# A change to a kernel

A Trainium2 kernel in Tile. Each change is traced through the code before it is run; then its result is given, and at the end why.

## The inputs

From the reference program:

~~~python
D_MODEL = 2048
BATCH = 1
SEQ = 256
DEPTH = 2
N_MIXERS = 2
N_CONV_LAYERS = (DEPTH + 1) // 2
N_SB_LAYERS = DEPTH // 2
N_HEADS = 16
HEAD_DIM = D_MODEL // N_HEADS
CONV_WIDTH = 31
FFN_CONV_WIDTH = 3
D_FF = 5632
BLOCK_Q = 128
RMS_EPS = 1e-6
LN_EPS = 1e-5
kernel_name = "hybrid_conformer_stickbreaking_convffn_adaln"
_drawn_inputs = setup_inputs
def setup_inputs(seed: int = 0) -> dict:
    key = jax.random.key(seed)
    ks = jax.random.split(key, 24)
    D, F = D_MODEL, D_FF
    nrm = jax.random.normal
    f32 = jnp.float32
    return {
        'x': nrm(ks[0], (BATCH, SEQ, D), f32),
        'c': nrm(ks[1], (BATCH, D), f32),
        'mix_norm_g': 1.0 + 0.01 * nrm(ks[2], (DEPTH, D), f32),
        'mix_mod_w': nrm(ks[3], (DEPTH, D, 3 * D), f32) * (0.5 * D ** -0.5),
        'mix_mod_b': 0.01 * nrm(ks[4], (DEPTH, 3 * D), f32),
        'cv_pw1_w': nrm(ks[5], (N_CONV_LAYERS, D, 2 * D), f32) * D ** -0.5,
        'cv_pw1_b': 0.01 * nrm(ks[6], (N_CONV_LAYERS, 2 * D), f32),
        'cv_dw_w': nrm(ks[7], (N_CONV_LAYERS, CONV_WIDTH, D), f32) * CONV_WIDTH ** -0.5,
        'cv_dw_b': 0.01 * nrm(ks[8], (N_CONV_LAYERS, D), f32),
        'cv_ln_g': 1.0 + 0.01 * nrm(ks[9], (N_CONV_LAYERS, D), f32),
        'cv_ln_b': 0.01 * nrm(ks[10], (N_CONV_LAYERS, D), f32),
        'cv_pw2_w': nrm(ks[11], (N_CONV_LAYERS, D, D), f32) * D ** -0.5,
        'cv_pw2_b': 0.01 * nrm(ks[12], (N_CONV_LAYERS, D), f32),
        'sb_qkv_w': nrm(ks[13], (N_SB_LAYERS, D, 3 * D), f32) * D ** -0.5,
        'sb_o_w': nrm(ks[14], (N_SB_LAYERS, D, D), f32) * D ** -0.5,
        'ffn_norm_g': 1.0 + 0.01 * nrm(ks[15], (DEPTH, D), f32),
        'ffn_mod_w': nrm(ks[16], (DEPTH, D, 3 * D), f32) * (0.5 * D ** -0.5),
        'ffn_mod_b': 0.01 * nrm(ks[17], (DEPTH, 3 * D), f32),
        'ffn_up_w': nrm(ks[18], (DEPTH, D, 2 * F), f32) * D ** -0.5,
        'ffn_dw_w': nrm(ks[19], (DEPTH, FFN_CONV_WIDTH, 2 * F), f32) * FFN_CONV_WIDTH ** -0.5,
        'ffn_dw_b': 0.01 * nrm(ks[20], (DEPTH, 2 * F), f32),
        'ffn_down_w': nrm(ks[21], (DEPTH, F, D), f32) * F ** -0.5,
        'final_norm_g': 1.0 + 0.01 * nrm(ks[22], (D,), f32),
    }
def setup_inputs(seed=0):
    import zlib
    import numpy as np
    out = dict(_drawn_inputs(seed))
    spreads = {}
    factors = {'mix_norm_g': 8.0,
     'mix_mod_b': 5.209,
     'cv_pw1_b': 8.0,
     'cv_dw_b': 8.0,
     'cv_ln_g': 8.0,
     'cv_ln_b': 21.606,
     'cv_pw2_b': 8.0,
     'ffn_norm_g': 8.0,
     'ffn_mod_b': 5.09,
     'ffn_dw_b': 8.0,
     'final_norm_g': 32.481}
    for name, (base, spread) in spreads.items():
        noise = np.random.default_rng([zlib.crc32(name.encode()), seed]).standard_normal(out[name].shape)
        drawn = base * np.exp(spread * noise) if base else spread * noise
        out[name] = __import__('jax').numpy.asarray(drawn.astype(out[name].dtype))
    for name, factor in factors.items():
        out[name] = (out[name] * factor).astype(out[name].dtype)
    return out
~~~

## The kernel

This version passes the check below. Parts that the changes do not touch are left out, as marked.

~~~python
import math
from contextlib import ExitStack
import numpy as np
import concourse.bass as bass
import concourse.tile as tile
from concourse import mybir
from concourse._compat import with_exitstack
F32 = mybir.dt.float32
F32R = mybir.dt.float32r
AF = mybir.ActivationFunctionType
ALU = mybir.AluOpType
PSUM = bass.MemoryType.PSUM
P = 128
PB = 8
PW = PB * P
RMS_EPS = 1e-6
LN_EPS = 1e-5
FIRST = 4
STAGGER = 2
POOL_TAPS = 11
PRODUCTS = 16
SKEW = {"z": (1, 1), "g0": (1, 1), "g1": (7, 3), "o": (3, 7)}
HEAD = 16
UBUFS = 9
M0 = 8
MORE_ROWS = 4
ROWS = 2
ROWS_AT = {**{c: (11,) for c in (1, 2, 3, 4, 5, 6, 8, 9, 10, 12)}, 14: (1, 4, 8, 12, 16), 15: (1, 4, 8, 12, 16), 16: (2, 6)}
ROWS_TAIL = 4
RATES = {"pw2": (0.9, 0.0), "up": (0.25, 0.25), "down": (0.4, 0.0), "qk": (0.3, 0.0), "v": (0.3, 0.0),
         "o": (0.3, 0.0), "up00a": (0.0, 0.0), "qk0a": (0.0, 0.0)}
PRIORITY = 100
def plan(nbs, kts, first, stagger=4):
    seq = []
    if first > 1:
        head, nbs = nbs[:first], nbs[first:]
        s = min(stagger, len(kts) // 2)
        seq += [(n, k) for k in kts[:len(kts) - s] for n in head]
        seq += [(n, k) for n in head for k in kts[len(kts) - s:]]
    return seq + [(n, k) for n in nbs for k in kts]
class Cfg:
    def __init__(self, D, T, H, F, CW, FW):
        self.D, self.T, self.H, self.F, self.CW, self.FW = D, T, H, F, CW, FW
        KD = self.KD = D // P
        KF = self.KF = F // P
        self.GH = 4
        self.rows0 = min(ROWS, KD // 4)
        def columns(items):
            cols, n = {}, 0
            for name, k in items:
                cols[name] = (n, n + k)
                n += k
            return cols, n
# ... lines 54 to 69 left out
        self.halves = [list(range(KF // 2)), list(range(KF // 2, KF))]
# ... lines 71 to 80 left out
        GH = self.GH
# ... lines 82 to 88 left out
        self.plans = pl
# ... lines 90 to 95 left out
def hybrid_trunk(ctx: ExitStack, tc: tile.TileContext, cfg: Cfg, io: dict):
    nc = tc.nc
    D, T, H = cfg.D, cfg.T, cfg.H
    KD, KF, CW, FW = cfg.KD, cfg.KF, cfg.CW, cfg.FW
    NT = T // P
    SC = 1.0 / math.sqrt(D // H)
    const = ctx.enter_context(tc.tile_pool(name="const", bufs=1))
    xpool = ctx.enter_context(tc.tile_pool(name="xpool", bufs=1))
    hpool = ctx.enter_context(tc.tile_pool(name="hpool", bufs=1))
    raw_pool = ctx.enter_context(tc.tile_pool(name="raw", bufs=6))
    w_pool = ctx.enter_context(tc.tile_pool(name="wsplit", bufs=4))
    tmp = ctx.enter_context(tc.tile_pool(name="tmp", bufs=2))
    mpool = ctx.enter_context(tc.tile_pool(name="mpool", bufs=3))
    acc = ctx.enter_context(tc.tile_pool(name="acc", bufs=5, space=PSUM))
    aux = ctx.enter_context(tc.tile_pool(name="aux", bufs=1, space=PSUM))
    def psum_acc():
        return acc.tile([P, 512], F32, name="ps")
    def psum_a():
        return aux.tile([P, 512], F32, name="auxa")
    def psum_b():
        return aux.tile([P, 512], F32, name="auxb", bufs=2)
    def t256(name="t", bufs=6):
        return tmp.tile([P, T], F32, name=name, bufs=bufs)
    xall = xpool.tile([P, KD * T], F32, name="x")
    xs = [xall[:, k * T:(k + 1) * T] for k in range(KD)]
    csr = const.tile([P, D], F32, name="csr")
    par = const.tile([P, cfg.ncols], F32, name="par")
    cst = const.tile([P, P + 16], F32, name="cst")
    tri = cst[:, 0:P]
    sel = cst[:, P:P + 16]
    ones_d = const.tile([P, P], F32, name="ones_d")
    nc.vector.memset(ones_d, 1.0 / D)
    ones = const.tile([P, P], F32, name="ones")
    nc.vector.memset(ones, 1.0)
    eps_r = const.tile([P, 1], F32, name="eps_r")
    nc.vector.memset(eps_r, RMS_EPS)
    eps_l = const.tile([P, 1], F32, name="eps_l")
    nc.vector.memset(eps_l, LN_EPS)
    one_c = const.tile([P, 1], F32, name="one_c")
    nc.vector.memset(one_c, 1.0)
    cpar = {}
    def pc(name, i0=0, n=None):
        if name in cfg.ccols:
            t, (a, b) = cpar["t"], cfg.ccols[name]
        else:
            t, (a, b) = par, cfg.cols[name]
        return t[:, a:b] if n is None else t[:, a + i0:a + i0 + n]
    side = []
    fill = []
    pace = {"rate": 0.0, "credit": 0.0, "side": 0.0, "steps": 0.0, "heads": 2}
    def advance(gens, k):
        for g in list(gens[:k]):
            if next(g, "end") == "end":
                gens.remove(g)
# ... lines 150 to 158 left out
    def in_order(n0):
        last = {}
        for ins in list(nc.cur_bb.bb.instructions)[n0:]:
            if ins.engine in last:
                tc.add_manual_dep(ins, last[ins.engine].name,
                                  mybir.DependencyInfo(mybir.DependencyClass.NoSync, mybir.DependencyReason.DATA),
                                  reason="in_order")
            if ins.engine in (nc.tensor.engine, nc.vector.engine, nc.scalar.engine, nc.gpsimd.engine):
                last[ins.engine] = ins
    def drain(gens):
        while gens:
            advance(gens, 1)
    stream = [(name, i) for name in cfg.order for i in range(-(-len(cfg.plans[name]) // PB))]
    raws, parts = [], []
    look = {"at": 0, "load": 1, "split": 1}
    def load(src, dst):
        tc.keep_in_program_order(nc.sync.dma_start(dst, src))
    def load_next():
        name, i = stream[len(raws)]
        blocks = cfg.plans[name][i * PB:(i + 1) * PB]
        n = len(blocks) * P
        v = raw_pool.tile([P, PW], F32, name="raw")
        load(io["w_" + name][i, :, :n], v[:, :n])
        raws.append((blocks, v, n))
    def split_next():
        blocks, v, n = raws[len(parts)]
        if stream[len(parts)][0] == "pw1":
            parts.append((blocks, v, None))
            return
        wh = w_pool.tile([P, PW], F32R, name="wh")
        wl = w_pool.tile([P, PW], F32R, name="wl")
        nc.scalar.copy(wh[:, :n], v[:, :n])
        nc.vector.tensor_tensor(wl[:, :n], v[:, :n], wh[:, :n].bitcast(F32), op=ALU.subtract)
        parts.append((blocks, wh, wl))
    def pieces(name):
        for i in range(-(-len(cfg.plans[name]) // PB)):
            at = look["at"]
            assert stream[at] == (name, i)
            look["at"] += 1
            while len(raws) < min(len(stream), at + 1 + look["load"]):
                load_next()
            while len(parts) < min(len(stream), at + 1 + look["split"]):
                split_next()
            yield parts[at]
    def set_rate(name):
        for stem, rate in RATES.items():
            if name.startswith(stem):
                pace["rate"], pace["credit"] = rate
    def gemm(name, xh, xl, done, after=None, width=None, halves=0):
        set_rate(name)
        left, ps, paired = {}, {}, []
        for nb, _ in cfg.plans[name]:
            left[nb] = left.get(nb, 0) + 1
        for blocks, wh, wl in pieces(name):
            for b, (nb, kt) in enumerate(blocks):
                first = nb not in ps
                if first and len(ps) < halves:
                    first = not paired
                    bank = psum_acc() if first else paired.pop()
                    ps[nb] = bank[:, 0:T] if first else bank[:, T:2 * T]
                    if first:
                        paired.append(bank)
                elif first:
                    ps[nb] = psum_acc()[:, :width or T]
                o = ps[nb]
                left[nb] -= 1
                c = slice(b * P, (b + 1) * P)
                nc.tensor.matmul(o, wh[:, c], xh[kt], start=first, stop=False, skip_group_check=halves > 0)
                nc.tensor.matmul(o, wh[:, c], xl[kt], start=False, stop=False, skip_group_check=halves > 0)
                nc.tensor.matmul(o, wl[:, c], xh[kt], start=False, stop=left[nb] == 0, skip_group_check=halves > 0)
                if left[nb] == 0:
                    with tc.high_priority(offset=PRIORITY):
                        done(nb, ps[nb])
            (after or tick)()
    modv = {m: const.tile([P, 3 * KD], F32, name=f"v_{m}") for m in ("mix0", "ffn0", "mix1", "ffn1")}
    mt_at = {"mix0": list(range(2 * KD)), "ffn0": list(range(4 * cfg.rows0, KD)) + list(range(2 * KD, 3 * KD))}
    mr_at = {"mix0": list(range(2 * KD // 4, 3 * KD // 4)),
             "ffn0": list(range(cfg.rows0)) + list(range(KD // 4, 2 * KD // 4))}
    bname = {"mix0": "mix_b0", "ffn0": "ffn_b0", "mix1": "mix_b1", "ffn1": "ffn_b1"}
    gname = {"mix0": "mix_g0", "ffn0": "ffn_g0", "mix1": "mix_g1", "ffn1": "ffn_g1"}
    macc = const.tile([P, 3 * KD], F32, name="macc")
    moda, have = {}, set()
    def mod_load(m, nb):
        v = mpool.tile([P, D], F32, name="mraw")
        load(io["mt_" + m][mt_at[m].index(nb) if m in mt_at else nb], v)
        return v
    def mod_reduce(m, nb, v):
        nc.vector.tensor_tensor_reduce(out=v, in0=v, in1=csr, scale=1.0, scalar=0.0, op0=ALU.mult, op1=ALU.add,
                                       accum_out=macc[:, nb:nb + 1])
    def mod_sum(m, nb, n):
        nc.vector.tensor_tensor(modv[m][:, nb:nb + n], macc[:, nb:nb + n], pc(bname[m], nb, n), op=ALU.add)
    def mod_scale(m, k0, n):
        if m not in moda:
            moda[m] = const.tile([P, KD], F32, name="a_" + m)
        nc.vector.scalar_tensor_tensor(moda[m][:, k0:k0 + n], modv[m][:, KD + k0:KD + k0 + n], 1.0,
                                       pc(gname[m], k0, n), op0=ALU.add, op1=ALU.mult)
    def mod_part(m, part, first=0):
        ahead = []
        for nb in range(part * KD + first, (part + 1) * KD):
            ahead.append((nb, mod_load(m, nb)))
            if len(ahead) > 1:
                mod_reduce(m, *ahead.pop(0))
            yield
        mod_reduce(m, *ahead.pop(0))
        mod_sum(m, part * KD + first, KD - first)
        if part == 1:
            mod_scale(m, 0, KD)
        have.add((m, part))
        yield
    def need(m, *parts):
        while not all((m, p) in have for p in parts):
            advance(fill, 1)
    def gate(m, nb):
        return modv[m][:, 2 * KD + nb:2 * KD + nb + 1]
    def h_tiles(i):
        return [hpool.tile([P, T + 2], F32R, name=f"{n}{i}") for n in ("hh", "hl")]
    def skewed(pool, kind, low, name):
        return pool.tile([P, T + 8 * SKEW[kind][low]], F32R, name=name)[:, :T]
    def split_act(t, hh, hl, bias=None):
        if bias is None:
            nc.scalar.copy(hh, t)
            nc.vector.tensor_tensor(hl, t, hh.bitcast(F32), op=ALU.subtract)
        else:
            nc.scalar.activation(hh, t, AF.Identity, bias=bias)
            nc.vector.scalar_tensor_tensor(hl, t, bias, hh.bitcast(F32), op0=ALU.add, op1=ALU.subtract)
    class Rms:
        def __init__(self):
            self.n = 0
            self.sum = tmp.tile([P, T], F32, name="sumsq", bufs=1)
        def add(self, x, engine=nc.gpsimd):
            sq = self.sum if self.n == 0 else t256()
            nc.scalar.activation(sq, x, AF.Square)
            self.n += 1
            self.last = sq
            if 1 < self.n < KD:
                engine.tensor_tensor(self.sum, self.sum, sq, op=ALU.add)
        def rstd(self):
            ps = psum_b()
            nc.tensor.matmul(ps[:, :T], ones_d, self.sum, start=True, stop=False)
            nc.tensor.matmul(ps[:, :T], ones_d, self.last, start=False, stop=True)
            return rstd_of(ps, eps_r)
    def act_tables(name):
        tc.keep_in_program_order(nc.scalar.preload_act_table_set(name))
    def rstd_of(ps, eps):
        std = t256()
        nc.scalar.activation(std, ps[:, :T], AF.Sqrt, bias=eps)
        rs = tmp.tile([P, T], F32, name="rstd", bufs=1)
        nc.vector.reciprocal(rs, std)
        return rs
    def modulate_tile(m, kt, rs, pool=False):
        t = t256()
        hh, hl = [v[:, :T] for v in h_tiles(kt)]
# ... lines 311 to 319 left out
    class Entry:
        def __init__(self, m):
            self.m, self.rms, self.raw, self.h = m, Rms(), {}, {}
            self.rs, self.shifted = None, 0
        def add(self, kt):
            need(self.m, 1)
            self.rms.add(xs[kt])
            a = moda[self.m][:, kt:kt + 1]
            hh, hl = h_tiles(kt)
            nc.scalar.activation(hh[:, :T], xs[kt], AF.Copy, scale=a)
            nc.vector.scalar_tensor_tensor(hl[:, :T], xs[kt], a, hh[:, :T].bitcast(F32), op0=ALU.mult, op1=ALU.subtract)
            self.raw[kt] = hh, hl
            if (self.m, 0) in have:
                self.shift()
        def shift(self):
            for kt in range(self.shifted, len(self.raw)):
                hh, hl = self.raw[kt]
                b = modv[self.m][:, kt:kt + 2]
                nc.scalar.copy(hh[:, T:], b)
                nc.vector.tensor_tensor(hl[:, T:], b, hh[:, T:].bitcast(F32), op=ALU.subtract)
            self.shifted = len(self.raw)
        def product(self, name, done, table=None):
            need(self.m, 0)
            self.shift()
            n, state = len(cfg.plans[name]), {"i": 0}
            def after():
                state["i"] += 1
                i = state["i"]
                if i >= max(1, min(2, n // PB - 1)) and self.rs is None:
                    self.rs = self.rms.rstd()
                    if table:
                        act_tables(table)
                if self.rs is not None:
                    free = KD if i * PB >= n else min(i * PB // FIRST, max(0, KD - STAGGER))
                    with tc.high_priority(offset=0):
                        for kt in range(len(self.h), free):
                            self.h[kt] = modulate_tile(self.m, kt, self.rs, pool=kt % 8 < 5)
                tick()
            def scaled(nb, ps):
                b = tmp.tile([P, 2], F32, name="bcol", bufs=4)
                t = t256()
                nc.vector.tensor_copy(b, ps[:, T:T + 2])
                nc.vector.tensor_tensor(t, ps[:, :T], self.rs, op=ALU.mult)
                nc.scalar.activation(t, t, AF.Identity, bias=b[:, 0:1])
                done(nb, t)
            gemm(name, [self.raw[k][0] for k in range(KD)], [self.raw[k][1] for k in range(KD)], scaled, after=after,
                 width=T + 2)
            return [self.h[k][0] for k in range(KD)], [self.h[k][1] for k in range(KD)]
    with ExitStack() as cv:
        cpool = cv.enter_context(tc.tile_pool(name="conv", bufs=1))
        early = ExitStack()
        cpool2 = early.enter_context(tc.tile_pool(name="conv2", bufs=1))
        cpar["t"] = cpool.tile([P, cfg.nccols], F32, name="cpar")
        crow = mpool.tile([P, D], F32, name="mraw")
# ... lines 374 to 378 left out
        for kt in range(KD):
# ... lines 380 to 384 left out
        rs = rms.rstd()
        cs = cpool.tile([P, KD], F32, name="cs")
        nc.scalar.activation(cs, pc("c"), AF.Silu)
        hot = cpool.tile([P, KD, 63], F32, name="hot")
        nc.vector.memset(hot, 0.0)
        nc.vector.tensor_copy(hot[:, :, 31:32], cs.unsqueeze(2))
        def gate_done():
            nc.vector.tensor_tensor(gb, modv["mix0"][:, 2 * KD:3 * KD], pc("pw2_b"), op=ALU.mult)
            have.add(("mix0", 2))
        def scale_done():
            mod_scale("ffn0", 0, KD)
            have.add(("ffn0", 1))
        rows_of = [("mix0", 2 * KD // 4, KD // 4, gate_done), ("ffn0", KD // 4, KD // 4, scale_done),
                   ("ffn0", 0, cfg.rows0, lambda: None)]
        row_chunks = [(m, c0 + i, k0) for m, c0, n, _ in rows_of for i in range(n) for k0 in range(0, KD, 4)]
        row_tiles, nrow = [], {"n": 0, "near": sum(map(len, ROWS_AT.values())) + ROWS_TAIL}
        def load_rows(most=2):
            while row_chunks and most:
                n = nrow["n"]
                near = n < nrow["near"]
                more = near and n % (3 + MORE_ROWS) >= 3
                if len(row_tiles) >= 3 + MORE_ROWS or sum(not t[1] for t in row_tiles) >= 3 and not more:
                    break
                m, c, k0 = row_chunks.pop(0)
                v = (cpool2.tile([P, 4 * 512], F32, name="mrow", bufs=MORE_ROWS) if more else
                     mpool.tile([P, 4 * 512], F32, name="mraw"))
                load(io["mr_" + m][mr_at[m].index(c), :, k0 * 512:(k0 + 4) * 512], v)
                row_tiles.append((v, more))
                nrow["n"] += 1
                most -= 1
        def mod_rows():
            later = []
            for m, c0, n, done in rows_of:
                ps = psum_a() if n else None
                for i in range(n):
                    for k0 in range(0, KD, 4):
                        v = row_tiles.pop(0)[0]
                        first, last = i == 0 and k0 == 0, i == n - 1 and k0 + 4 >= KD
                        for g in range(4):
                            nc.tensor.matmul(ps[32 * g:32 * g + 32, :], hot[:, k0 + g, 31 - i:63 - i],
                                             v[:, g * 512:(g + 1) * 512], start=first, stop=last,
                                             tile_position=(0, 32 * g))
                        load_rows()
                        if later:
                            later.pop(0)()
                        if last:
                            rows = cpool.tile([P, 512], F32, name="rows")
                            nc.scalar.copy(rows, ps)
                        yield
                if n:
                    ps2 = psum_acc()
                    def turn(rows=rows, n=n, ps2=ps2):
                        for b in range(4):
                            nc.tensor.matmul(ps2[:, b * n:(b + 1) * n], rows[:, b * P:(b + 1) * P], sel[:, :n],
                                             start=True, stop=True)
                    def bias(m=m, c0=c0, n=n, ps2=ps2, done=done):
                        o = modv[m][:, c0 * 4:(c0 + n) * 4].rearrange("p (c b) -> p b c", b=4)
                        v = pc(bname[m], c0 * 4, n * 4).rearrange("p (c b) -> p b c", b=4)
                        nc.vector.tensor_tensor(o, ps2[:, :4 * n].rearrange("p (b c) -> p b c", b=4), v, op=ALU.add)
                        done()
                    later += [turn, bias]
            while later:
                later.pop(0)()
                yield
        def mods0():
            yield from mod_rows()
            if cfg.rows0 * 4 < KD:
                yield from mod_part("ffn0", 0, 4 * cfg.rows0)
            have.add(("ffn0", 0))
        gb = cpool.tile([P, KD], F32, name="gb")
        ready = {"k": 0}
        ys = [cpool.tile([P, T], F32, name=f"y{j}") for j in range(KD)]
        for kt in range(KD):
            nc.gpsimd.tensor_tensor(ys[kt], xs[kt], rs, op=ALU.mult)
        htiles = [h_tiles(kt) for kt in range(KD)]
        hf = [v[0][:, :T].bitcast(F32) for v in htiles]
        spare = [v[1] for v in htiles]
        act_tables("sigmoid_and_others")
        def start_tile():
            kt = ready["k"]
            if kt == KD:
                return
            for nb in (KD + kt, kt):
                mod_reduce("mix0", nb, mod_load("mix0", nb))
                mod_sum("mix0", nb, 1)
            mod_scale("mix0", kt, 1)
            nc.scalar.activation(hf[kt], ys[kt], AF.Identity, bias=modv["mix0"][:, kt:kt + 1],
                                 scale=moda["mix0"][:, kt:kt + 1])
            ready["k"] += 1
        PADW = CW - 1
        us = [cpool2.tile([P, PADW + T], F32, name=f"u{i}") for i in range(UBUFS)]
        for u in us:
            nc.gpsimd.memset(u[:, :PADW], 0.0)
        m1 = cpool2.tile([P, T], F32, name="m1")
        dm = cpool.tile([P, T], F32, name="dm")
        banks, left = {}, {}
        homes = [psum_b, psum_acc, psum_b, psum_a] + [psum_acc] * 4
        def pw1_piece(piece):
            blocks, w, _ = piece
            for b, (nb, kt) in enumerate(blocks):
                j = nb % KD
                first = j not in banks
                if first:
                    banks[j], left[j] = (homes.pop(0) if homes else psum_acc)(), 2 * KD
                left[j] -= 1
                nc.tensor.matmul(banks[j][:, nb // KD * T:(nb // KD + 1) * T], w[:, b * P:(b + 1) * P], hf[kt],
                                 start=first, stop=left[j] == 0, skip_group_check=True)
        def gate_act(j):
            sg = t256()
            nc.scalar.activation(sg, banks[j][:, T:2 * T], AF.Sigmoid, bias=pc("pw1_b", j + KD, 1))
            return sg
        def gate_mul(j, sg):
            nc.vector.scalar_tensor_tensor(us[j % UBUFS][:, PADW:], banks.pop(j)[:, :T], pc("pw1_b", j, 1), sg,
                                           op0=ALU.add, op1=ALU.mult)
        tap = lambda j, k: pc("cdw", j * CW + k, 1)
        conv_ps, conv_banks = {}, []
        def conv_first(j):
            if len(conv_banks) < 2:
                conv_banks.append(psum_b())
            conv_ps[j] = conv_banks[j % 2][:, j // 2 % 2 * T:(j // 2 % 2 + 1) * T]
            nc.scalar.activation(conv_ps[j], us[j % UBUFS][:, PADW:], AF.Identity, bias=pc("cdb", j, 1),
                                 scale=tap(j, PADW))
        def conv_tap(j, k):
            nc.vector.scalar_tensor_tensor(conv_ps[j], us[j % UBUFS][:, k:k + T], tap(j, k), conv_ps[j],
                                           op0=ALU.mult, op1=ALU.add)
        prods = []
        def conv_prod(j, i):
            v = spare.pop(0) if spare else hpool.tile([P, T + 2], F32R, name=f"hl{len(prods) % PRODUCTS}")
            prods.append(v)
            pr = v[:, :T].bitcast(F32)
            nc.scalar.activation(pr, us[j % UBUFS][:, i:i + T], AF.Copy, scale=tap(j, i))
            return pr
        def conv_sum(j):
            nc.vector.tensor_tensor(ys[j], ys[j], conv_ps.pop(j), op=ALU.add)
        st = {}
        JC = M0 + 2
        def y_sum(j):
            b = j >= M0
            if j in (0, M0):
                st[b] = psum_acc()
            nc.tensor.matmul(st[b][:, :T], ones_d, ys[j], start=j in (0, M0), stop=j in (M0 - 1, KD - 1))
        def first_mean():
            nc.scalar.activation(m1, st[0][:, :T], AF.Copy, scale=KD / M0)
            nc.vector.scalar_tensor_tensor(dm, m1, (KD - JC) / KD - 1.0, st[0][:, :T], op0=ALU.mult, op1=ALU.add)
            st["sq"] = psum_acc()
        def y_centre(j):
            nc.vector.tensor_tensor(ys[j], ys[j], m1, op=ALU.subtract)
        def y_square(j):
            sq = t256()
            nc.scalar.activation(sq, ys[j], AF.Square)
            return sq
        def y_square_sum(j, sq):
            nc.tensor.matmul(st["sq"][:, :T], ones_d, sq, start=j == 0, stop=j == KD - 1)
        start_tile()
        pw1 = pieces("pw1")
        for i in range(KD * HEAD // PB):
            pw1_piece(next(pw1))
            if (i + 1) % (HEAD // PB) == 0:
                start_tile()
        fill.append(mods0())
        load_rows(3 + MORE_ROWS)
        look["load"], look["split"] = 5, 0
        load(io["params"], par)
        load(io["consts"], cst)
        here = len(nc.cur_bb.bb.instructions)
        NH = HEAD // 2
        nd = PADW - POOL_TAPS
        per_pair = 2 * KD // PB
        rest = (KD - NH) * per_pair - 2
        upto = [-(-rest * min(c + 1, KD - 2) // (KD - 2)) for c in range(KD + 1)]
        gates_at = {}
        for i in range(NH, KD):
            done = min(c for c in range(KD) if upto[c] + 2 >= (i - NH + 1) * per_pair)
            gates_at.setdefault(min(done + 2, i - 1), []).append(i)
        centred, squares, squared = 0, [], []
        sgs = {j: gate_act(j) for j in range(2)}
# ... lines 561 to 563 left out
        for _ in range(2):
            pw1_piece(next(pw1))
        for c in range(KD + 1):
# ... lines 567 to 575 left out
            for s in range(nd):
# ... lines 577 to 579 left out
                while c < KD and made < min(POOL_TAPS, (s + 1) * POOL_TAPS // (nd - 4) + 1):
                    pr = conv_prod(c, made)
                    if made == 1:
                        nc.gpsimd.tensor_tensor(ys[c], prev, pr, op=ALU.add)
                    elif made > 1:
                        nc.gpsimd.tensor_tensor(ys[c], ys[c], pr, op=ALU.add)
                    prev = pr
                    made += 1
                if c == 0 and s % 2 == 1 and 2 + s // 2 < NH:
                    j = 2 + s // 2
                    gate_mul(j, gate_act(j))
                if s in (0, 7, 14)[:upto[c] - (upto[c - 1] if c else 0)]:
                    pw1_piece(next(pw1))
                if s in ROWS_AT.get(c, ()):
                    advance(fill, 1)
                if s == (3 if c < KD else 0) and c > 1:
                    conv_sum(c - 2)
                    if c - 2 >= JC:
                        y_centre(c - 2)
                        squares.append(c - 2)
                    y_sum(c - 2)
                if s in (6, 10) and c > M0 + 2 and centred < JC:
                    y_centre(centred)
                    squares.append(centred)
# ... lines 604 to 607 left out
                if s == 15:
                    for j in late:
                        gate_mul(j, sgs.pop(j))
                if s == (16 if c + 1 in late else 11) and c + 1 < KD:
                    conv_first(c + 1)
            for j, sq in squared:
                y_square_sum(j, sq)
        assert centred == JC and squares == [KD - 2]
        squared = [(KD - 2, y_square(KD - 2))]
        act_tables("sqrt_and_others")
        conv_sum(KD - 1)
        y_centre(KD - 1)
        squared.append((KD - 1, y_square(KD - 1)))
        y_sum(KD - 1)
        for j, sq in squared:
            y_square_sum(j, sq)
        split_next()
        nc.vector.tensor_tensor(dm, dm, st[1][:, :T], op=ALU.add)
        var = t256()
        nc.scalar.activation(var, dm, AF.Square)
        nc.vector.tensor_tensor(var, st["sq"][:, :T], var, op=ALU.subtract)
        rs = rstd_of(var, eps_l)
        act_tables("silu_and_others")
        nc.vector.tensor_tensor(dm, dm, rs, op=ALU.mult)
        for _ in range(ROWS_TAIL):
            advance(fill, 1)
        assert not any(more for _, more in row_tiles)
        early.close()
        zpool = cv.enter_context(tc.tile_pool(name="z", bufs=1))
        zs, zt = [], []
        for j in range(KD + 1):
            if j < KD:
                zt.append(t256())
                nc.vector.tensor_tensor(zt[j], ys[j], rs, op=ALU.mult)
                nc.vector.tensor_tensor(zt[j], zt[j], dm, op=ALU.subtract)
                nc.scalar.activation(zt[j], zt[j], AF.Silu, bias=pc("ln_b", j, 1), scale=pc("ln_g", j, 1))
            if j > 0:
                zs.append([skewed(zpool, "z", n == "zl", f"{n}{j - 1}") for n in ("zh", "zl")])
                split_act(zt[j - 1], *zs[j - 1])
            if j in (1, 2, 4):
                split_next()
        look["split"] = 3
        in_order(here)
        entry = Entry("ffn0")
        def pw2_done(nb, ps):
            need("mix0", 2)
            t = t256()
            nc.scalar.activation(t, ps[:, :T], AF.Identity, bias=gb[:, nb:nb + 1], scale=gate("mix0", nb))
            nc.vector.tensor_tensor(xs[nb], xs[nb], t, op=ALU.add)
            entry.add(nb)
        act_tables("sqrt_and_others")
        gemm("pw2", [z[0] for z in zs], [z[1] for z in zs], pw2_done, halves=8)
        drain(fill)
    def ffn(i, entry, out):
        m = f"ffn{i}"
        NG = KF // 2 + 1
        with ExitStack() as fs:
            gpool = fs.enter_context(tc.tile_pool(name=f"g{i}", bufs=1))
            gh, gl = [None] * KF, [None] * KF
            pend = {}
            def conv3(ps, nb):
                y = t256()
                w = lambda k: pc(f"fdw{i}", nb * FW + k, 1)
                nc.scalar.activation(y, ps[:, :T], AF.Identity, bias=pc(f"fdb{i}", nb, 1), scale=w(FW - 1))
                for k in range(FW - 1):
                    s = FW - 1 - k
                    nc.vector.scalar_tensor_tensor(y[:, s:], ps[:, :T - s], w(k), y[:, s:],
                                                   op0=ALU.mult, op1=ALU.add)
                return y
            def up_done(nb, ps):
                pend[nb] = conv3(ps, nb)
                j = nb % KF
                if not (j in pend and j + KF in pend):
                    return
                yg, yv = pend.pop(j), pend.pop(j + KF)
                s = t256()
                nc.scalar.activation(s, yg, AF.Silu)
                nc.vector.tensor_tensor(s, s, yv, op=ALU.mult)
                gh[j] = skewed(gpool, f"g{i}", 0, f"gh{j % NG}")
                gl[j] = skewed(gpool, f"g{i}", 1, f"gl{j % NG}")
                nc.scalar.copy(gh[j], s)
                nc.vector.tensor_tensor(gl[j], s, gh[j].bitcast(F32), op=ALU.subtract)
            def down_done(h):
                def done(nb, ps):
                    nc.vector.scalar_tensor_tensor(xs[nb], ps[:, :T], gate(m, nb), xs[nb],
                                                   op0=ALU.mult, op1=ALU.add)
                    if h == 1 and i == 0:
                        out.add(nb)
                    elif h == 1:
                        out.add(xs[nb])
                        nc.scalar.activation(xs[nb], xs[nb], AF.Copy, scale=pc("fin_g", nb, 1))
                return done
            hh, hl = entry.product(f"up{i}0a", up_done)
            gemm(f"up{i}0b", hh, hl, up_done)
            gemm(f"up{i}1a", hh, hl, up_done)
            need(m, 2)
            gemm(f"down{i}0", gh, gl, down_done(0))
            gemm(f"up{i}1b", hh, hl, up_done)
            act_tables("sqrt_and_others")
            gemm(f"down{i}1", gh, gl, down_done(1))
    def mods1():
        yield from mod_part("ffn0", 2)
        for m, part in (("mix1", 1), ("mix1", 0), ("mix1", 2), ("ffn1", 1), ("ffn1", 0), ("ffn1", 2)):
            yield from mod_part(m, part)
    fill.append(mods1())
    entry1 = Entry("mix1")
    ffn(0, entry, entry1)
    pace["side"] = 1.0
    with ExitStack() as at:
        apool = at.enter_context(tc.tile_pool(name="attn", bufs=1))
        t2 = at.enter_context(tc.tile_pool(name="attn2", bufs=2))
        GH = cfg.GH
        VN = GH * P
        oh, ol = [None] * H, [None] * H
        CO = T + P
        qk, vs = {}, {}
        tri_r = apool.tile([P, P], F32R, name="tri_r")
        nc.scalar.copy(tri_r, tri)
        def attention(h):
            q, k, v, vc = qk[h], qk[H + h], vs[h // GH], (h % GH) * P
            zp = psum_a()
            nc.tensor.matmul(zp[:, 0:T], k[:, 0:P], q, start=True, stop=True)
            nc.tensor.matmul(zp[:, T:CO], k[:, P:2 * P], q[:, P:2 * P], start=True, stop=True)
            z = zp[:, :CO]
            e = t2.tile([P, CO], F32, name="e", bufs=3)
            nc.scalar.activation(e, z, AF.Abs)
            nc.scalar.activation(e, e, AF.Exp, scale=-1.0)
            lg = t2.tile([P, CO], F32, name="lg")
            nc.scalar.activation(lg, e, AF.Ln, bias=one_c)
            mk = t2.tile([P, CO], F32, name="e", bufs=3)
            nc.vector.scalar_tensor_tensor(mk, z, 0.0, lg, op0=ALU.max, op1=ALU.add)
            nc.vector.scalar_tensor_tensor(lg, z, 0.0, lg, op0=ALU.min, op1=ALU.subtract)
            for c0 in (0, T):
                nc.gpsimd.affine_select(out=mk[:, c0:c0 + P], in_=mk[:, c0:c0 + P], pattern=[[1, P]],
                                        compare_op=ALU.is_gt, fill=0.0, base=0, channel_multiplier=-1)
            mh = t2.tile([P, CO], F32R, name="mh", bufs=1)
            ml = t2.tile([P, CO], F32R, name="ml", bufs=1)
            yield
            nc.scalar.copy(mh, mk)
            nc.vector.tensor_tensor(ml, mk, mh.bitcast(F32), op=ALU.subtract)
            yield
            yield
            sp = psum_b()
            nc.tensor.matmul(sp[:, :CO], tri_r, mh, start=True, stop=False)
            nc.tensor.matmul(sp[:, :CO], tri_r, ml, start=False, stop=False)
            nc.tensor.matmul(sp[:, P:T], ones, mk[:, T:CO], start=False, stop=True)
            nc.vector.tensor_tensor(lg, lg, sp[:, :CO], op=ALU.subtract)
            a = t2.tile([P, CO], F32, name="e", bufs=3)
            nc.scalar.activation(a, lg, AF.Exp)
            for c0 in (0, T):
                nc.gpsimd.affine_select(out=a[:, c0:c0 + P], in_=a[:, c0:c0 + P], pattern=[[1, P]],
                                        compare_op=ALU.is_gt, fill=0.0, base=0, channel_multiplier=-1)
            yield
            yield
            op = psum_b()
            nc.tensor.matmul(op[:, 0:P], v[:, 0, vc:vc + P], a[:, 0:P], start=True, stop=True)
            nc.tensor.matmul(op[:, P:T], v[:, 0, vc:vc + P], a[:, P:T], start=True, stop=False)
            nc.tensor.matmul(op[:, P:T], v[:, 1, vc:vc + P], a[:, T:CO], start=False, stop=True)
            oh[h] = skewed(apool, "o", 0, f"oh{h}")
            ol[h] = skewed(apool, "o", 1, f"ol{h}")
            nc.scalar.copy(oh[h], op[:, :T])
            nc.vector.tensor_tensor(ol[h], op[:, :T], oh[h].bitcast(F32), op=ALU.subtract)
        def start_head(h):
            if h in qk and H + h in qk and h // GH in vs:
                side.append(attention(h))
        def qk_done(nb, ps):
            if nb < H:
                t = t2.tile([P, T], F32, name="q", bufs=2)
                nc.scalar.activation(t, ps[:, :T], AF.Copy, scale=SC)
            else:
                t = t2.tile([P, T], F32, name="k", bufs=3)
# ... lines 779 to 781 left out
        def v_product(g):
            vps = [psum_acc() for _ in range(NT)]
            name = f"v{g}"
            set_rate(name)
            KP = PB // GH
            for blocks, wh, wl in pieces(name):
                for k in range(len(blocks) // GH):
                    kt = blocks[k * GH][1]
                    w = slice(k * VN, (k + 1) * VN)
                    for t in range(NT):
                        xh, xl = hh[kt][:, t * P:(t + 1) * P], hl[kt][:, t * P:(t + 1) * P]
                        o = vps[t][:, :VN]
                        nc.tensor.matmul(o, xh, wh[:, w], start=kt == 0, stop=False)
                        nc.tensor.matmul(o, xh, wl[:, w], start=False, stop=False)
                        nc.tensor.matmul(o, xl, wh[:, w], start=False, stop=kt == KD - 1)
                tick()
            v = t2.tile([P, NT, VN], F32, name="v")
            for t in range(NT):
                nc.scalar.copy(v[:, t, :], vps[t][:, :VN])
            vs[g] = v
            for h in range(g * GH, (g + 1) * GH):
                start_head(h)
        for g in range(H // GH):
            if g == 0:
                hh, hl = entry1.product("qk0a", qk_done, "natural_log_exp_and_others")
                v_product(g)
            else:
                v_product(g)
                gemm(f"qk{g}a", hh, hl, qk_done)
            gemm(f"qk{g}b", hh, hl, qk_done)
        drain(side)
        entry = Entry("ffn1")
        def o_done(nb, ps):
            nc.vector.scalar_tensor_tensor(xs[nb], ps[:, :T], gate("mix1", nb), xs[nb], op0=ALU.mult, op1=ALU.add)
            entry.add(nb)
        need("mix1", 2)
        act_tables("sqrt_and_others")
        gemm("o", oh, ol, o_done)
    rms = Rms()
    ffn(1, entry, rms)
    drain(fill)
    rs = rms.rstd()
    for k in range(KD):
        eng = nc.gpsimd if k % 8 in (2, 4, 6) else nc.vector
        eng.tensor_tensor(xs[k], xs[k], rs, op=ALU.mult)
        if k % 2 == 1:
            nc.sync.dma_start(io["out"][k // 2], xall[:, (k - 1) * T:(k + 1) * T])
def _cols(v):
    return np.ascontiguousarray(np.asarray(v).reshape(-1, P).T)
def _pack(w, seq):
    K, N = w.shape
    w4 = w.reshape(K // P, P, N // P, P)
    n = -(-len(seq) // PB)
    out = np.zeros((n, P, PB, P), np.float32)
    for i, (nb, kt) in enumerate(seq):
        out[i // PB, :, i % PB] = w4[kt, :, nb]
    return out.reshape(n, P, PW)
def _rows(w, n):
    K, N = w.shape
    return np.ascontiguousarray(w.reshape(K // P, P, N // n, n).transpose(2, 1, 0, 3)).reshape(N // n, P, -1)
def layout(inp, H):
    inp = {k: np.asarray(v) for k, v in inp.items()}
    x = inp["x"][0]
    T, D = x.shape
    F = inp["ffn_down_w"].shape[1]
    CW, FW = inp["cv_dw_w"].shape[1], inp["ffn_dw_w"].shape[1]
    cfg = Cfg(D, T, H, F, CW, FW)
    KD, KF = cfg.KD, cfg.KF
    par = np.zeros((P, cfg.ncols), np.float32)
    cpar = np.zeros((P, cfg.nccols), np.float32)
    def put(name, a):
        s, e = cfg.cols[name]
        par[:, s:e] = a
    def cput(name, a):
        s, e = cfg.ccols[name]
        cpar[:, s:e] = a
# ... lines 858 to 910 left out
def build(nc, cfg, arrays):
    io = {k: nc.dram_tensor(f"in_{k}", v.shape, F32, kind="ExternalInput").ap() for k, v in arrays.items()}
    io["out"] = nc.dram_tensor("out_0", (cfg.KD // 2, P, 2 * cfg.T), F32, kind="ExternalOutput").ap()
    with tile.TileContext(nc) as tc:
        hybrid_trunk(tc, cfg, io)
def unpack(cfg, o):
    o = o.reshape(cfg.KD // 2, P, 2, cfg.T).transpose(0, 2, 1, 3).reshape(cfg.D, cfg.T)
    return np.ascontiguousarray(o.T).reshape(1, cfg.T, cfg.D)
N_HEADS = 16
# ... lines 920 to 922 left out
    cfg, arrays = layout(inputs, N_HEADS)
# ... lines 924 to 928 left out
~~~

## The check

Each version is built for the chip and then run in the instruction-level simulator with its race detector on. The run must end, and the outputs must be finite and agree with the reference within bounds. A version can fail by a data race, a semaphore race, a deadlock, NaN or inf, wrong values, a read of memory that it has not written, or a refusal by the build. The simulator fills memory that was never written with NaN and refuses most reads of bytes that still belong to an earlier tile. Tile gives a tile its slot at its first write; tiles of one tag take their slots in the order in which the code first writes them, while other ready work may be reordered; a deadlock over slots is found when the kernel is built. The race detector takes semaphore waits and drains, with what follows from them, as order. Queue order serves between TensorE's matmuls and transposes, except in the row-tile case below; on another engine it does not order a compute instruction's write after an earlier compute instruction's read, whatever the distance. It also counts as data races, when nothing orders them, two engines on one PSUM bank and 32-partition quadrant, reads included; two matmuls from different row tiles of one tiling mode into one bank and quadrant; and two Pool instructions in which different Q7 cores both read or both write the same 16 partitions, the cores being counted from each operand's start partition. A wait on an engine's compute instruction covers its earlier compute instructions. Most reads of SBUF or PSUM bytes last written under another tensor's name are refused, padding included.

## Change 1, to the kernel above

~~~diff
--- before.py
+++ after.py
@@ -19,7 +19,7 @@
 STAGGER = 2
 POOL_TAPS = 11
 PRODUCTS = 16
-SKEW = {"z": (1, 1), "g0": (1, 1), "g1": (7, 3), "o": (3, 7)}
+SKEW = {"z": (1, 1), "g0": (1, 1), "g1": (1, 1), "o": (1, 1)}
 HEAD = 16
 UBUFS = 9
 M0 = 8
@@ -28,7 +28,9 @@
 ROWS_AT = {**{c: (11,) for c in (1, 2, 3, 4, 5, 6, 8, 9, 10, 12)}, 14: (1, 4, 8, 12, 16), 15: (1, 4, 8, 12, 16), 16: (2, 6)}
 ROWS_TAIL = 4
 RATES = {"pw2": (0.9, 0.0), "up": (0.25, 0.25), "down": (0.4, 0.0), "qk": (0.3, 0.0), "v": (0.3, 0.0),
-         "o": (0.3, 0.0), "up00a": (0.0, 0.0), "qk0a": (0.0, 0.0)}
+         "o": (0.4, 0.0), "up00a": (0.0, 0.0), "qk0a": (0.0, 0.0),
+         "up00b": (0.27, -1.5), "up10a": (0.0, 0.0), "up10b": (0.25, -2.0), "v0": (0.3, -1.0)}
+QUIET = 6
 PRIORITY = 100
 def plan(nbs, kts, first, stagger=4):
     seq = []
@@ -180,7 +182,7 @@
         v = raw_pool.tile([P, PW], F32, name="raw")
         load(io["w_" + name][i, :, :n], v[:, :n])
         raws.append((blocks, v, n))
-    def split_next():
+    def split_next(later=False):
         blocks, v, n = raws[len(parts)]
         if stream[len(parts)][0] == "pw1":
             parts.append((blocks, v, None))
@@ -188,8 +190,12 @@
         wh = w_pool.tile([P, PW], F32R, name="wh")
         wl = w_pool.tile([P, PW], F32R, name="wl")
         nc.scalar.copy(wh[:, :n], v[:, :n])
-        nc.vector.tensor_tensor(wl[:, :n], v[:, :n], wh[:, :n].bitcast(F32), op=ALU.subtract)
         parts.append((blocks, wh, wl))
+        def low():
+            nc.vector.tensor_tensor(wl[:, :n], v[:, :n], wh[:, :n].bitcast(F32), op=ALU.subtract)
+        if later:
+            return low
+        low()
     def pieces(name):
         for i in range(-(-len(cfg.plans[name]) // PB)):
             at = look["at"]
@@ -204,13 +210,16 @@
         for stem, rate in RATES.items():
             if name.startswith(stem):
                 pace["rate"], pace["credit"] = rate
-    def gemm(name, xh, xl, done, after=None, width=None, halves=0):
+    def gemm(name, xh, xl, done, after=None, width=None, halves=0, ready=None, quiet=0):
         set_rate(name)
         left, ps, paired = {}, {}, []
+        todo = -(-len(cfg.plans[name]) // PB)
         for nb, _ in cfg.plans[name]:
             left[nb] = left.get(nb, 0) + 1
         for blocks, wh, wl in pieces(name):
             for b, (nb, kt) in enumerate(blocks):
+                while ready and not ready(kt):
+                    advance(side, pace["heads"])
                 first = nb not in ps
                 if first and len(ps) < halves:
                     first = not paired
@@ -229,6 +238,9 @@
                 if left[nb] == 0:
                     with tc.high_priority(offset=PRIORITY):
                         done(nb, ps[nb])
+            todo -= 1
+            if todo < quiet:
+                pace["rate"] = 0.0
             (after or tick)()
     modv = {m: const.tile([P, 3 * KD], F32, name=f"v_{m}") for m in ("mix0", "ffn0", "mix1", "ffn1")}
     mt_at = {"mix0": list(range(2 * KD)), "ffn0": list(range(4 * cfg.rows0, KD)) + list(range(2 * KD, 3 * KD))}
@@ -397,13 +409,13 @@
         rows_of = [("mix0", 2 * KD // 4, KD // 4, gate_done), ("ffn0", KD // 4, KD // 4, scale_done),
                    ("ffn0", 0, cfg.rows0, lambda: None)]
         row_chunks = [(m, c0 + i, k0) for m, c0, n, _ in rows_of for i in range(n) for k0 in range(0, KD, 4)]
-        row_tiles, nrow = [], {"n": 0, "near": sum(map(len, ROWS_AT.values())) + ROWS_TAIL}
+        row_tiles, nrow = [], {"n": 0, "near": sum(map(len, ROWS_AT.values())) + ROWS_TAIL, "bias": False}
         def load_rows(most=2):
             while row_chunks and most:
                 n = nrow["n"]
                 near = n < nrow["near"]
                 more = near and n % (3 + MORE_ROWS) >= 3
-                if len(row_tiles) >= 3 + MORE_ROWS or sum(not t[1] for t in row_tiles) >= 3 and not more:
+                if len(row_tiles) >= 3 + MORE_ROWS or sum(not t[1] for t in row_tiles) >= (3 if near else 2) and not more:
                     break
                 m, c, k0 = row_chunks.pop(0)
                 v = (cpool2.tile([P, 4 * 512], F32, name="mrow", bufs=MORE_ROWS) if more else
@@ -425,8 +437,8 @@
                                              v[:, g * 512:(g + 1) * 512], start=first, stop=last,
                                              tile_position=(0, 32 * g))
                         load_rows()
-                        if later:
-                            later.pop(0)()
+                        if later and (later[0][0] or nrow["bias"]):
+                            later.pop(0)[1]()
                         if last:
                             rows = cpool.tile([P, 512], F32, name="rows")
                             nc.scalar.copy(rows, ps)
@@ -442,14 +454,19 @@
                         v = pc(bname[m], c0 * 4, n * 4).rearrange("p (c b) -> p b c", b=4)
                         nc.vector.tensor_tensor(o, ps2[:, :4 * n].rearrange("p (b c) -> p b c", b=4), v, op=ALU.add)
                         done()
-                    later += [turn, bias]
+                    later += [(True, turn), (False, bias)]
             while later:
-                later.pop(0)()
+                later.pop(0)[1]()
                 yield
         def mods0():
-            yield from mod_rows()
-            if cfg.rows0 * 4 < KD:
-                yield from mod_part("ffn0", 0, 4 * cfg.rows0)
+            part = mod_part("ffn0", 0, 4 * cfg.rows0) if cfg.rows0 * 4 < KD else iter(())
+            for _ in mod_rows():
+                yield
+                if nrow["bias"]:
+                    nrow["steps"] = nrow.get("steps", 0) + 1
+                    if nrow["steps"] % 3 != 0:
+                        next(part, None)
+            yield from part
             have.add(("ffn0", 0))
         gb = cpool.tile([P, KD], F32, name="gb")
         ready = {"k": 0}
@@ -542,7 +559,7 @@
             if (i + 1) % (HEAD // PB) == 0:
                 start_tile()
         fill.append(mods0())
-        load_rows(3 + MORE_ROWS)
+        load_rows(1)
         look["load"], look["split"] = 5, 0
         load(io["params"], par)
         load(io["consts"], cst)
@@ -592,6 +609,8 @@
                     pw1_piece(next(pw1))
                 if s in ROWS_AT.get(c, ()):
                     advance(fill, 1)
+                if c == KD and s == 0:
+                    low = split_next(later=True)
                 if s == (3 if c < KD else 0) and c > 1:
                     conv_sum(c - 2)
                     if c - 2 >= JC:
@@ -621,14 +640,16 @@
         y_sum(KD - 1)
         for j, sq in squared:
             y_square_sum(j, sq)
-        split_next()
+        low()
         nc.vector.tensor_tensor(dm, dm, st[1][:, :T], op=ALU.add)
         var = t256()
         nc.scalar.activation(var, dm, AF.Square)
+        nc.vector.tensor_tensor(ys[0], ys[0], dm, op=ALU.subtract)
         nc.vector.tensor_tensor(var, st["sq"][:, :T], var, op=ALU.subtract)
+        nc.vector.tensor_tensor(ys[1], ys[1], dm, op=ALU.subtract)
         rs = rstd_of(var, eps_l)
         act_tables("silu_and_others")
-        nc.vector.tensor_tensor(dm, dm, rs, op=ALU.mult)
+        nrow["bias"] = True
         for _ in range(ROWS_TAIL):
             advance(fill, 1)
         assert not any(more for _, more in row_tiles)
@@ -638,8 +659,9 @@
         for j in range(KD + 1):
             if j < KD:
                 zt.append(t256())
+                if j > 1:
+                    nc.vector.tensor_tensor(ys[j], ys[j], dm, op=ALU.subtract)
                 nc.vector.tensor_tensor(zt[j], ys[j], rs, op=ALU.mult)
-                nc.vector.tensor_tensor(zt[j], zt[j], dm, op=ALU.subtract)
                 nc.scalar.activation(zt[j], zt[j], AF.Silu, bias=pc("ln_b", j, 1), scale=pc("ln_g", j, 1))
             if j > 0:
                 zs.append([skewed(zpool, "z", n == "zl", f"{n}{j - 1}") for n in ("zh", "zl")])
@@ -697,14 +719,14 @@
                         out.add(xs[nb])
                         nc.scalar.activation(xs[nb], xs[nb], AF.Copy, scale=pc("fin_g", nb, 1))
                 return done
-            hh, hl = entry.product(f"up{i}0a", up_done)
+            hh, hl = entry.product(f"up{i}0a", up_done, "silu_and_others")
             gemm(f"up{i}0b", hh, hl, up_done)
             gemm(f"up{i}1a", hh, hl, up_done)
             need(m, 2)
             gemm(f"down{i}0", gh, gl, down_done(0))
             gemm(f"up{i}1b", hh, hl, up_done)
             act_tables("sqrt_and_others")
-            gemm(f"down{i}1", gh, gl, down_done(1))
+            gemm(f"down{i}1", gh, gl, down_done(1), quiet=QUIET)
     def mods1():
         yield from mod_part("ffn0", 2)
         for m, part in (("mix1", 1), ("mix1", 0), ("mix1", 2), ("ffn1", 1), ("ffn1", 0), ("ffn1", 2)):
@@ -723,8 +745,11 @@
         qk, vs = {}, {}
         tri_r = apool.tile([P, P], F32R, name="tri_r")
         nc.scalar.copy(tri_r, tri)
+        ones_r = apool.tile([P, P], F32R, name="ones_r")
+        nc.scalar.copy(ones_r, ones)
         def attention(h):
             q, k, v, vc = qk[h], qk[H + h], vs[h // GH], (h % GH) * P
+            yield
             zp = psum_a()
             nc.tensor.matmul(zp[:, 0:T], k[:, 0:P], q, start=True, stop=True)
             nc.tensor.matmul(zp[:, T:CO], k[:, P:2 * P], q[:, P:2 * P], start=True, stop=True)
@@ -750,7 +775,8 @@
             sp = psum_b()
             nc.tensor.matmul(sp[:, :CO], tri_r, mh, start=True, stop=False)
             nc.tensor.matmul(sp[:, :CO], tri_r, ml, start=False, stop=False)
-            nc.tensor.matmul(sp[:, P:T], ones, mk[:, T:CO], start=False, stop=True)
+            nc.tensor.matmul(sp[:, P:T], ones_r, mh[:, T:CO], start=False, stop=False)
+            nc.tensor.matmul(sp[:, P:T], ones_r, ml[:, T:CO], start=False, stop=True)
             nc.vector.tensor_tensor(lg, lg, sp[:, :CO], op=ALU.subtract)
             a = t2.tile([P, CO], F32, name="e", bufs=3)
             nc.scalar.activation(a, lg, AF.Exp)
@@ -809,23 +835,25 @@
                 v_product(g)
                 gemm(f"qk{g}a", hh, hl, qk_done)
             gemm(f"qk{g}b", hh, hl, qk_done)
-        drain(side)
         entry = Entry("ffn1")
         def o_done(nb, ps):
+            if not entry.raw:
+                act_tables("sqrt_and_others")
             nc.vector.scalar_tensor_tensor(xs[nb], ps[:, :T], gate("mix1", nb), xs[nb], op0=ALU.mult, op1=ALU.add)
             entry.add(nb)
         need("mix1", 2)
         act_tables("sqrt_and_others")
-        gemm("o", oh, ol, o_done)
+        gemm("o", oh, ol, o_done, ready=lambda kt: oh[kt] is not None, quiet=QUIET)
+    assert not side
     rms = Rms()
     ffn(1, entry, rms)
     drain(fill)
     rs = rms.rstd()
-    for k in range(KD):
-        eng = nc.gpsimd if k % 8 in (2, 4, 6) else nc.vector
-        eng.tensor_tensor(xs[k], xs[k], rs, op=ALU.mult)
-        if k % 2 == 1:
-            nc.sync.dma_start(io["out"][k // 2], xall[:, (k - 1) * T:(k + 1) * T])
+    for k, n in [(0, 4), (4, 4), (8, 4), (12, 2), (14, 2)]:
+        v = xall[:, k * T:(k + n) * T].rearrange("p (k t) -> p k t", k=n)
+        nc.vector.tensor_tensor(v, v, rs.unsqueeze(1).to_broadcast([P, n, T]), op=ALU.mult)
+        for i in range(k, k + n, 2):
+            nc.sync.dma_start(io["out"][i // 2], xall[:, i * T:(i + 2) * T])
 def _cols(v):
     return np.ascontiguousarray(np.asarray(v).reshape(-1, P).T)
 def _pack(w, seq):
~~~

### Trace

**Step 1. The hunks.**
- `SKEW`: "g1" and "o" tiles become T+8 wide; both shrink.
- `RATES`, `QUIET`: pacing of `fill`, with new stems and negative credits.
- `split_next(later)`: the `wl` subtraction may be deferred.
- `gemm`: `ready` advances `side`; `quiet` zeroes the rate over the last pieces.
- `row_tiles`, `load_rows`: limit of 2 "mraw" tiles past `near`; first call loads 1.
- `mod_rows`: `bias` waits for `nrow["bias"]`.
- `mods0`: `mod_part("ffn0", 0, 8)` is interleaved with `mod_rows`.
- Layer norm: `ys - dm`, then times `rs`.
- `product` gets a table; attention gets a leading `yield`, `ones_r`, and mh/ml in place of mk.
- `drain(side)` is replaced by `ready`.
- Output: broadcast multiplies on VectorE.

**Step 2. Deferred `wl`.** At c = 16, s = 0, `low = split_next(later=True)` takes pw2 piece 0: pw1 has 64 pieces, `upto` stops growing at c = 13, and load lookahead 5 has put raws 64 to 68 in. No other split comes before `low()`. The loop then splits three more, so four "wh"/"wl" tiles fill four slots. The subtraction precedes every matmul on `wl`. Closed.

**Step 3. Row tiles.** `load_rows(1)` loads chunk 0. Advance 1 pops it and loads 1, 2; advance 2 pops 1 and loads 3, 4; the list reaches 7 tiles at advance 7. `near` is 10 + 5 + 5 + 2 + 4 = 26. Advance 19 loads chunk 25; chunk 26 waits until advance 23. After 26 advances chunks 0 to 25 are consumed, so the "more" assertion holds. Is the list ever empty at a pop? No: it has 4 tiles at advance 23 and 2 after advance 26, and a pop that leaves one "mraw" allows another load.

**Step 4. "mraw" slots with the interleaved part.** At advance 24 the load of column block 9 finds chunk 23, block 8 and chunk 26 outstanding. The reduce of block 8 directly follows and needs no later load, so a slot comes free. Advance 26 is the same with block 9's reduce. No cycle follows.

**Step 5. The deferred `bias`.** `ps2` of the first group is written by `turn` at advance 17 and read at advance 23. During that time `acc` also holds st[1] and st["sq"]: three of five banks. `gate_done` runs before pw2. Closed.

**Step 6. Who writes modv["ffn0"], and when is it declared ready?** Columns 8 to 15 come from `mod_part`, through `mod_sum(m, part * KD + first, KD - first)`. Columns 0 to 7 come from the third row group, `("ffn0", 0, cfg.rows0, lambda: None)` with rows0 = 2, through its `bias`. The question is whether `("ffn0", 0)` enters `have` only after both.

`mod_part` itself ends with `have.add((m, part))`. Formerly it ran after all of `mod_rows`. Now it is stepped inside the loop.
- Advances 1 to 22 run before `nrow["bias"] = True`.
- Advance 22+s has steps = s and calls `next(part)` unless s is a multiple of 3.
- Calls fall at s = 1, 2, 4, 5, 7, 8, 10, 11, 13. The first eight load blocks 8 to 15; the ninth reduces block 15, sums and adds `("ffn0", 0)`. That is advance 35.

Row chunks number 16 + 16 + 8 = 40. Advance 40 consumes chunk 39. Advance 41 runs `turn`, advance 42 runs `bias` and writes columns 0 to 7. The flag is therefore set seven advances before those columns exist.

**Step 7. Does a reader fall between advances 35 and 42?** `pw2_done` calls `entry.add(nb)`. It first does `need(self.m, 1)`, satisfied by `scale_done` at advance 34 (chunk 33). It then tests `if (self.m, 0) in have: self.shift()`. `shift` starts at `self.shifted` = 0 and reads `modv[self.m][:, kt:kt + 2]` into `hh[:, T:]`.

Pacing: pw2 has 32 pieces at rate 0.9, and `fill` has done 26 advances on entry. `tick` and the pw2 plan are left out, so two plans are tried with the rate taken as advances per tick.
- Eight columns first (as `halves=8` suggests): 12 pieces pass, about 10 advances, reaching 36. Block 0 finishes in piece 13; the flag is in `have`, and columns 0 and 1 are read unwritten. Blocks 1 to 7 follow before advance 42 too.
- Four columns first: block 0 finishes in piece 7; `need` brings the count to 34. Within one or two ticks it is 35, and the next `add` shifts from kt = 0.

Escaping would need sixteen advances before the first `add`, or no `add` over seven advances. Neither fits the printed rate.

**Step 8. Does Tile order the read after the later write?** The read is traced before the `bias` write, so the dependency is write after read: the write waits for the read. The bytes of `v_ffn0` columns 0 to 7 have no earlier writer under that name; `mod_scale` and `scale_done` concern columns 16 to 31. The const tile is therefore read where it was never written, which is NaN fill. `self.shifted` moves on, so these columns are never redone; `scaled` would add `b[:, 0:1]` from them.

**Step 9. The rest, briefly.** Layer norm: (ys − dm)·rs equals the old form, each ys subtracted once. In `o`, `oh[h]` and `ol[h]` are set in one step and the generator ends there, so `assert not side` holds; `gemm` holds acc banks, which attention does not use. `ones_r` and `mh` are both F32R, and `mh` is copied after the mask on mk. Removing "drain(side)" leaves the pool open until `gemm` ends. The final multiply has both inputs in SBUF from partition 0; the Trainium skill's quadrant hazard for two SBUF inputs needs differing start quadrants. The wording of the change to `RATES` only affects pacing.

**Step 10. Weighing.** The one fault found is the early `have.add` inside `mod_part`, met when the first feed-forward entry shifts its columns. It rests on the tracing order, not on schedule luck, apart from the unseen `tick`. The forecast is a read of never-written memory in `shift`, with NaN as its consequence if the run were carried on.

Verdict before the run: it reads memory that it has not written, or goes out of bounds (chance of passing: 8 in 100).

### Result

The version read memory that it had not written, or went out of bounds.

~~~text
RuntimeError: Attempt to read data for sbuf tensor v_ffn0_97 (id: 16) accessed memory that's uninitialized
~~~

## Trying a fix

Steps 6 to 8 found it: `v_ffn0_97` (id 16) is the tile named `v_ffn0`, that is `modv["ffn0"]`, read by `shift`. `mod_part` must not declare `("ffn0", 0)` for columns 8 to 15 alone; `mods0` already declares it after both writers.

~~~diff
--- before.py
+++ after.py
@@ -276,5 +276,6 @@
         if part == 1:
             mod_scale(m, 0, KD)
-        have.add((m, part))
+        if first == 0:
+            have.add((m, part))
         yield
     def need(m, *parts):
~~~

The flag now enters `have` only in `mods0`, after the third group's `bias` and the interleaved part. `drain(fill)` precedes `product`, whose `shift` covers all columns not yet shifted. Every other `mod_part` call has `first` at 0 and still sets its flag. No tile or bank is added. The remaining risk is a fault in the later attention or output changes that the early stop hid. Chance of passing: 85 in 100.

The patched version passed the check.

The patched version passed the whole check, so the read of unwritten columns of `v_ffn0_97` is gone; `shift` still reads them, but after their write. It was not run on a chip. The patch cures the fault: `if first == 0:` leaves `("ffn0", 0)` to the end of `mods0`, after both writers. The interleaving stays; given up is only the early flag, so columns 8 to 15 are declared with columns 0 to 7. No other printed `mod_part` call passes a nonzero `first`.

## Why change 1 failed

The rule is in the check: a version fails by a read of memory that it has not written. Tile keeps two accesses to the same bytes, one of them a write, in the order in which they are traced, so a read traced before the first write stays before it. The kernel before the change exhausted `mod_rows` before starting `mod_part`, so the flag came after both writers.

The fault would also be met on a chip: by the code, whatever lies in SBUF would be taken as the shift, and `scaled` adds its product with the weights.

The trace in hindsight. Step 6 decided it: the flag at advance 35, the columns at 42; recounted, both hold.

One false step: step 3, "the list reaches 7 tiles at advance 7". Chunks 6 to 12, seven tiles, are already listed after advance 6. Its later numbers (26, 19, 23, 4 and 2) stand.

Step 7 rested on the left-out `tick` and pw2 plan, which it says; the result shows a read before the write, but not which plan applies. Step 5 leans on partly left-out bank use. That the first run reached the simulator settles the slot-cycle question of step 4 for that build, and the patched version passed with the same interleaving.

To carry over. When a generator that sets a readiness flag at its end is interleaved with another that writes part of the same tile, check that the flag is set, in traced order, after the first write of every byte that its readers may read. Either count the steps of both, or set the flag only when both have done their writes, as the patch does.
